# A change to a kernel

A Trainium2 kernel in Tile. Each change is traced through the code before it is run; then its result is given, and at the end why.

## The inputs

From the reference program:

~~~python
D_MODEL = 1024
BATCH = 1
SEQ = 1024
DEPTH = 1
DEC_BATCH = 8
DEC_SEQ = 1
PAST_LEN = 8192
PAGE_SIZE = 128
D_CONV = D_MODEL
CONV_A_WIDTH = 31
D_SSM = D_MODEL
SSM_HEAD_DIM = 64
SSM_HEADS = D_SSM // SSM_HEAD_DIM
SSM_GROUPS = 2
D_STATE = 128
SSM_CONV_WIDTH = 4
SSM_CHUNK = 128
D_XBC = D_SSM + 2 * SSM_GROUPS * D_STATE
D_MIX = D_CONV + D_SSM
D_IN = 2 * D_CONV + D_SSM + D_XBC + SSM_HEADS
D_FF = 2816
FFN_RES_WEIGHT = 0.5
NORM_EPS = 1e-5
kernel_name = "hybrid_conformerconv_ssd_macaron_step"
_first_inputs = setup_inputs
_narrow_inputs = setup_inputs
~~~

The reference program's inputs, by name, type and shape:

~~~text
x_prompt: float32 [1, 1024, 1024]
x_sample: float32 [8, 1, 1024]
state_conv_a: float32 [1, 8, 30, 1024]
state_conv_b: float32 [1, 8, 3, 1536]
state_ssm: float32 [1, 8, 16, 64, 128]
ffn1_norm: float32 [1, 1024]
ffn1_w_gate: float32 [1, 1024, 2816]
ffn1_w_up: float32 [1, 1024, 2816]
ffn1_w_down: float32 [1, 2816, 1024]
mix_norm: float32 [1, 1024]
w_in: float32 [1, 1024, 4624]
conv_dw_w: float32 [1, 31, 1024]
conv_dw_b: float32 [1, 1024]
conv_ln_g: float32 [1, 1024]
conv_ln_b: float32 [1, 1024]
ssm_conv_w: float32 [1, 4, 1536]
ssm_conv_b: float32 [1, 1536]
ssm_dt_bias: float32 [1, 16]
ssm_a_log: float32 [1, 16]
ssm_d: float32 [1, 16]
ssm_norm: float32 [1, 1024]
w_out: float32 [1, 2048, 1024]
ffn2_norm: float32 [1, 1024]
ffn2_w_gate: float32 [1, 1024, 2816]
ffn2_w_up: float32 [1, 1024, 2816]
ffn2_w_down: float32 [1, 2816, 1024]
final_norm: float32 [1024]
~~~

## The kernel

This version passes the check below. Parts that the changes do not touch are left out, as marked.

~~~python
import numpy as np
import concourse.bass as bass
import concourse.tile as tile
from concourse import mybir
F32 = mybir.dt.float32
F32R = mybir.dt.float32r
I32 = mybir.dt.int32
AF = mybir.ActivationFunctionType
ALU = mybir.AluOpType
P = 128
D_ = 1024
KT = 8
FF = 2816
NFT = FF // P
# ... lines 15 to 17 left out
WA = 31
WB = 4
EPS = 1e-5
NPR = 512
# ... lines 22 to 28 stand in the diff
_o = 0
for _n, _w in (
    ("ffn1_norm", 8), ("mix_norm", 8), ("ffn2_norm", 8), ("final_norm", 8),
    ("dw_w", 8 * WA), ("dw_b", 8), ("ln_g", 8), ("ln_b", 8),
    ("sc_w", 12 * WB), ("sc_b", 12), ("ssm_norm", 8), ("dskip", 8),
    ("dt_bias", 16), ("a_log", 16),
):
    _V[_n] = (_o, _w)
    _o += _w
# ... lines 38 to 43 stand in the diff
    n = 1
    for d in x.shape[1:]:
        n *= d
    return n
class Clock:
    def __init__(self):
        self.ready, self.used, self.late = {}, {}, []
    def at(self, name, eng):
        if name not in self.ready:
            return 0.0
        t, e = self.ready[name]
        return t + (eng.own if e is eng else LATENCY)
    def reuse(self, new, old):
        self.used[named(new)] = max(self.used.get(named(old), 0.0), self.ready.get(named(old), (0.0,))[0])
    def defer(self, eng, reads, write, fn):
        self.late.append((eng, [named(r) for r in reads], named(write), fn))
    def settle(self, reads, write):
        i = 0
        while i < len(self.late):
            eng, r, w, fn = self.late[i]
            if w in reads or w == write or write in r:
                self.late.pop(i)
                fn()
                i = 0
            else:
                i += 1
    def note(self, eng, reads, write, cost):
        self.settle(reads, write)
        s = max(eng.t, self.used.get(write, 0.0), self.at(write, eng))
        for r in reads:
            s = max(s, self.at(r, eng))
        e = s + cost
        eng.t = eng.free(s, e)
        self.ready[write] = (e, eng)
        for r in reads:
            self.used[r] = max(self.used.get(r, 0.0), e)
    def can(self, eng, names, now, tol, but=None):
        if eng.t > now + eng.ahead:
            return False
        lim = max(eng.t, now) + tol if eng.ahead else now - MARGIN
        for q in self.late:
            if q is but:
                break
            if q[2] in names:
                return False
        return all(self.at(n, eng) <= lim for n in names)
    def pump(self, now):
        again = True
        while again:
            again = False
            for q in self.late:
                if self.can(q[0], q[1] + [q[2]], now, 0.0, q):
                    self.late.remove(q)
                    q[3]()
                    again = True
                    break
class Eng:
    def __init__(self, clk, eng, cost, own, ahead):
        self.clk, self.eng, self.cost, self.own, self.ahead, self.t = clk, eng, cost, own, ahead, 0.0
    def free(self, s, e):
        return e
    def __getattr__(self, op):
        f = getattr(self.eng, op)
        def call(*a, **k):
            aps = [x for x in (*a, *k.values()) if hasattr(x, "shape")]
            out = k["out"] if "out" in k else a[0]
            self.clk.note(self, [named(x) for x in aps if x is not out], named(out), self.cost(op, aps, k))
            return f(*a, **k)
        return call
class Queue(Eng):
    line = 0.0
    def free(self, s, e):
        return s + 0.5
def cost_v(op, aps, k):
    return 0.07 + (0.0062 if op == "reciprocal" else 0.00104) * max(size(x) for x in aps) + 0.06 * any(hasattr(k.get(q), "shape") for q in ("scalar", "scalar1"))
class CostS:
    def __init__(self):
        self.table = None
    def __call__(self, op, aps, k):
        c = 0.095 + 0.00083 * size(k["out"]) + 0.0935 * sum(hasattr(k.get(q), "shape") for q in ("scale", "bias"))
# ... lines 124 to 138 left out
def body(tc, xt0, xt1, vec, tri, eye, hexp, wgu1, wgu2,
# ... lines 140 to 142 left out
    PS = bass.MemoryType.PSUM
    cons = tc.alloc_tile_pool(name="cons", bufs=1)
    wp = tc.alloc_tile_pool(name="wp", bufs=3)
# ... lines 146 to 148 left out
    pm = tc.alloc_tile_pool(name="pm", bufs=4, space=PS)
    px = tc.alloc_tile_pool(name="px", bufs=4, space=PS)
    dr = tc.alloc_tile_pool(name="dr", bufs=1, space=bass.MemoryType.DRAM)
    clk = Clock()
    V = Eng(clk, nc.vector, cost_v, 0.12, AHEAD_V)
    S = Eng(clk, nc.scalar, CostS(), 0.05, AHEAD_S)
    T = Eng(clk, nc.tensor, cost_t, 0.0, 0.0)
    D = Queue(clk, nc.sync, cost_d, 0.0, 0.0)
    A = Queue(clk, nc.scalar, cost_d, 0.0, 0.0)
    G = nc.gpsimd
    uid = [0]
    def store(out, in_):
        clk.defer(D, [in_], out, lambda: D.dma_start(out=out, in_=in_))
    def need(eng, *tiles, banks=0):
        return eng, [named(t) for t in tiles], banks
    def slot(n=SLOT, dt=F32, nm="s"):
        uid[0] += 1
        t = sp.tile([P, SLOT], dt, tag="slot", name=f"{nm}{uid[0]}")
        return t[:, :n]
    def tiny(n, nm="t", dt=F32, bufs=None):
        uid[0] += 1
        return tp.tile([P, n], dt, tag=f"tiny{nm}", name=f"{nm}{uid[0]}", bufs=bufs)
    banks = [[0.0, None] for _ in range(4)]
    def aux():
        uid[0] += 1
        t = px.tile([P, 512], F32, tag="aux", name=f"aux{uid[0]}")
        min((q for q in banks if q[1] is None), key=lambda q: q[0])[1] = t
        return t
    def drop(t):
        q = next(q for q in banks if q[1] is t)
        q[0], q[1] = clk.used.get(named(t), 0.0), None
# ... lines 180 to 197 stand in the diff
    def fmm(out, lhsT, rhs):
        T.matmul(out, lhsT, rhs, start=True, stop=True)
    def tr(out, in_, idn):
        T.transpose(out, in_, idn)
    vc = cons.tile([P, NV], F32, name="vc")
    D.dma_start(out=vc[:, :32], in_=vec[:, :32])
    def vv(nm, i=0, w=1):
        o = _V[nm][0] + i
        return vc[:, o:o + w]
# ... lines 207 to 215 left out
    def constants():
        D.dma_start(out=triu, in_=tri)
        D.dma_start(out=wdt_raw, in_=wdt)
        D.dma_start(out=sext[:, :WB - 1], in_=scb)
        yield need(S, wdt_raw)
        w3 = wdt_raw.rearrange("p (k m) -> p k m", k=KT)
        S.activation(out=wdt_hl[:, :, 0], in_=w3, func=AF.Copy)
        yield need(V, wdt_hl)
        V.tensor_tensor(out=wdt_hl[:, :, 1], in0=w3, in1=wdt_hl[:, :, 0].bitcast(F32), op=ALU.subtract)
        yield need(S, vc)
        S.activation(out=aneg, in_=vv("a_log", 0, 16), func=AF.Exp)
        yield need(V, aneg)
        V.tensor_scalar(out=aneg, in0=aneg, scalar1=-1.0, scalar2=None, op0=ALU.mult)
    uctx = cons.tile([P, KT, WA - 1], F32, name="uctx")
    xctx = cons.tile([P, 12, WB - 1], F32, name="xctx")
    hst = [cons.tile([P, 512], F32, name=f"hst{g}") for g in range(2)]
    xsp = [dr.tile([KT, P, NTOK[h]], F32, name=f"xsp{h}") for h in range(2)]
# ... lines 233 to 257 stand in the diff
        for k in range(nk):
            ah, al = acts[k]
            wh = hi[:, k * m:k * m + m]
            wl = lo[:, k * m:k * m + m]
            for j, (ww, aa) in enumerate(((wh, ah), (wh, al), (wl, ah))):
                for q, (c, n) in zip(ps, blocks or BLOCKS[h]):
                    T.matmul(q[:m, :n], ww, aa[:, c:c + n], start=k == 0 and j == 0, stop=k == nk - 1 and j == 2)
            if k % CHUNK == CHUNK - 1:
                run.step()
    def rsqrt_small(v, n):
# ... lines 268 to 270 left out
        V.tensor_scalar(out=t, in0=v.bitcast(I32), scalar1=1, scalar2=None, op0=ALU.logical_shift_right)
        V.tensor_scalar(out=y.bitcast(I32), in0=t, scalar1=-1, scalar2=0x5F3759DF, op0=ALU.mult, op1=ALU.add)
        for _ in range(3):
            V.scalar_tensor_tensor(out=a, in0=y, scalar=-0.5, in1=y, op0=ALU.mult, op1=ALU.mult)
            V.tensor_tensor(out=a, in0=a, in1=v, op=ALU.mult)
            V.scalar_tensor_tensor(out=y, in0=a, scalar=1.5, in1=y, op0=ALU.add, op1=ALU.mult)
# ... lines 277 to 284 left out
        V.tensor_scalar(out=v, in0=ps[:, :nch], scalar1=1.0 / dim, scalar2=EPS, op0=ALU.mult, op1=ALU.add)
        drop(ps)
        return rsqrt_small(v, nch)
    def spread(y, n):
        pb = [aux()]
# ... lines 290 to 295 left out
    def gather(pb, n, out, scale=1.0):
# ... lines 297 to 300 left out
    def rstd_task(acc, n, dim, out):
        yield need(T, acc, banks=1)
        y = rstd_stat(acc, n, dim)
        yield need(T, y, banks=1 + (n > NPR))
        pb = spread(y, n)
        yield need(S, *pb)
        gather(pb, n, out)
    def add_sq(acc, t, first):
# ... lines 309 to 312 left out
        S.activation(out=q, in_=t, func=AF.Square)
        clk.defer(V, [q], acc, lambda: V.tensor_tensor(out=acc, in0=acc, in1=q, op=ALU.add))
    def rms_task(st, h, gname, spill=None):
        n = NTOK[h]
        rs = slot(n, nm="rs")
        yield from rstd_task(st.acc, n, D_, rs)
        hn = []
        last = None
        for k in range(KT + 1):
            if k < KT:
                yield need(V, st.x[k], rs)
                t = slot(n, nm="hn")
                V.scalar_tensor_tensor(out=t, in0=st.x[k][:, :n], scalar=vv(gname, k), in1=rs, op0=ALU.mult, op1=ALU.mult)
                if spill:
                    store(spill[k], st.x[k][:, :n])
                st.x[k] = None
            if last is not None:
                yield need(S, last)
# ... lines 331 to 336 stand in the diff
        while len(st.x) < min(d + 2, KT):
            t = slot(NTOK[h], nm="x")
            D.dma_start(out=t, in_=src[len(st.x)])
# ... lines 340 to 350 stand in the diff
        def gate(f):
# ... lines 352 to 358 stand in the diff
            if late_norm:
                for q, o, r in each(ps, h, t, st.rs):
                    V.tensor_tensor(out=o, in0=q, in1=r, op=ALU.mult)
                S.activation(out=t, in_=t, func=AF.Silu)
            else:
                for q, o in each(ps, h, t):
                    S.activation(out=o, in_=q, func=AF.Silu)
            return ps
        def up(f):
            def go(w):
                cur["u"] = mmt(h)
                mm3(cur["u"], w, st.hn, h, KT)
            def post():
                t = cur.pop(("t", f))
                for q, o in each(cur.pop("u"), h, t):
                    V.tensor_tensor(out=o, in0=o, in1=q, op=ALU.mult)
                if late_norm:
                    V.tensor_tensor(out=t, in0=t, in1=st.rs, op=ALU.mult)
                hs[f] = split(t, h)
# ... lines 378 to 394 stand in the diff
                    add_sq(st.acc, st.x[d], d == 0)
# ... lines 396 to 402 stand in the diff
            c, m = ((0, TAIL), (TAIL, n - TAIL))[b]
            def go(w):
                if b == 0:
                    kept[d] = w
                cur["d"] = [mmt(1)[0]]
                mm3(cur["d"], kept[d], [hs[f0 + i] for i in range(nf)], h, nf, blocks=((c, m),))
            def post():
                o = st.x[d][:, c:c + m]
                V.scalar_tensor_tensor(out=o, in0=cur["d"][0][:, :m], scalar=0.5, in1=o, op0=ALU.mult, op1=ALU.add)
                if d == 0:
                    st.acc = slot(m, nm="acc")
# ... lines 414 to 422 stand in the diff
                out += [gate(done), up(done)]
                done += 1
            if last and gi == len(groups) - 1:
                out += [end(d, b) for b in range(2) for d in range(KT)]
            else:
                out += [down(gi, d) for d in range(KT)]
        return out
    def win_units(h, st, mx):
        def ready():
            return st.hn is not None
        n = NTOK[h]
        cur = {}
        def mmul(m, post):
# ... lines 436 to 442 stand in the diff
                for q, o in each(cur.pop(KT + i), h, sg):
                    S.activation(out=o, in_=q, func=AF.Sigmoid)
            def post_a():
                sg = cur["sg"]
# ... lines 447 to 449 left out
                else:
                    S.activation(out=u[:, :WA - 1], in_=uctx[:, i, :], func=AF.Copy)
                for q, o, r in each(cur.pop(i), h, u[:, WA - 1:], sg):
                    V.tensor_tensor(out=o, in0=r, in1=q, op=ALU.mult)
                if h == 0:
                    S.activation(out=uctx[:, i, :], in_=u[:, NPR:NPR + WA - 1], func=AF.Copy)
                else:
                    store(ca_p[i], u[:, NPR:NPR + WA - 1])
                mx.u.append(u)
            return [mmul(KT + i, post_b), mmul(i, post_a)]
        def dtu():
            def go(w):
                ps = cur["dt"] = mmt(h)
                for k, (ah, al) in enumerate(st.hn):
                    both = wdt_hl[:, k].rearrange("p j m -> p (j m)")
                    for j, (ww, aa) in enumerate(((both, ah), (both[:, :HEADS], al))):
                        for q, (c, w) in zip(ps, BLOCKS[h]):
                            T.matmul(q[:ww.shape[-1], :w], ww, aa[:, c:c + w], start=k == 0 and j == 0,
                                     stop=k == KT - 1 and j == 1)
                    run.step()
            def post():
# ... lines 471 to 477 stand in the diff
                r = slot(SLOT, nm="xr")
                if h == 0:
                    G.memset(r[:, :WB - 1], 0.0)
                else:
                    S.activation(out=r[:, :WB - 1], in_=xctx[:, i, :], func=AF.Copy)
                for q, o in each(ps, h, r[:, WB - 1:]):
                    S.activation(out=o, in_=q, func=AF.Copy)
                if h == 0:
                    S.activation(out=xctx[:, i, :], in_=r[:, NPR:NPR + WB - 1], func=AF.Copy)
                    S.activation(out=sext[:, WB - 1, i, :], in_=r[:, NPR + WB - 1:NPR + WB - 1 + NS], func=AF.Copy)
                else:
                    store(cb_p[i], r[:, NPR:NPR + WB - 1])
                run.add([taps(i, r)], True)
            return mmul(24 + i, post)
        def taps(i, r):
            yield need(S, r)
            y = slot(n, nm="xc")
            S.activation(out=y[:, :NPR], in_=r[:, :NPR], func=AF.Identity, scale=vv("sc_w", i * WB), bias=vv("sc_b", i))
# ... lines 496 to 504 left out
            for k in range(1, WB):
                yield need(V, y)
                V.scalar_tensor_tensor(out=y[:, :NPR], in0=r[:, k:k + NPR], scalar=vv("sc_w", i * WB + k),
                                       in1=y[:, :NPR], op0=ALU.mult, op1=ALU.add)
            del r
            yield need(S, y)
            S.activation(out=y, in_=y, func=AF.Silu)
# ... lines 512 to 515 left out
        def zu(i):
            def post():
                z = slot(n, nm="z")
                for q, o in each(cur.pop(16 + i), h, z):
                    S.activation(out=o, in_=q, func=AF.Silu)
                store(zsp[h][i], z)
                mx.z += 1
                if i == KT - 1:
                    st.hn = None
            return mmul(16 + i, post)
        out = []
        for i in range(KT):
            out += glu(i)
        out.append(dtu())
# ... lines 530 to 538 stand in the diff
                if j == 0:
                    reload(st, h, xsp[h], d)
                cur["p"] = mmt(h)
                mm3(cur["p"], w, mx.ysh if j else mx.yah, h, KT)
            def post():
                for q, o in each(cur["p"], h, st.x[d]):
                    V.tensor_tensor(out=o, in0=q, in1=o, op=ALU.add)
                if j:
# ... lines 547 to 562 stand in the diff
        nch = NCH + (h == 0)
        w = nch * HEADS
        yield need(T, mx.dtT, banks=1)
        ps = aux()
# ... lines 567 to 576 left out
        V.tensor_tensor(out=c3(x), in0=p4[:, :, 0], op=ALU.add,
                        in1=vv("dt_bias", 0, 16)[:, None, :].to_broadcast([P, nch, HEADS]))
        yield need(V, x)
        V.tensor_tensor(out=c3(x), in0=c3(x), in1=p4[:, :, 1], op=ALU.add)
        drop(ps)
        yield need(V, x)
        e = tl("de")
        V.scalar_tensor_tensor(out=e, in0=x, scalar=-1.0, in1=x, op0=ALU.mult, op1=ALU.max)
        yield need(S, e)
        S.activation(out=e, in_=e, func=AF.Exp, scale=-1.0)
        yield need(V, e)
        q = tl("dq")
        V.tensor_scalar(out=q, in0=e, scalar1=2.0, scalar2=None, op0=ALU.add)
# ... lines 590 to 592 left out
        V.tensor_tensor(out=e, in0=e, in1=q, op=ALU.mult)
        yield need(V, e)
        V.tensor_tensor(out=q, in0=e, in1=e, op=ALU.mult)
        yield need(V, q)
        p = tl("dp")
        V.tensor_scalar(out=p, in0=q, scalar1=1.0 / 17, scalar2=None, op0=ALU.mult)
# ... lines 599 to 601 left out
        V.tensor_scalar(out=x, in0=x, scalar1=0.0, scalar2=None, op0=ALU.max)
        V.scalar_tensor_tensor(out=p, in0=p, scalar=1.0, in1=e, op0=ALU.add, op1=ALU.mult)
        yield need(V, p)
        mx.dt = tl("dt")
        V.scalar_tensor_tensor(out=mx.dt, in0=p, scalar=2.0, in1=x, op0=ALU.mult, op1=ALU.add)
        yield need(V, mx.dt)
        mx.a = tl("da")
        V.tensor_tensor(out=c3(mx.a), in0=c3(mx.dt), op=ALU.mult,
                        in1=aneg[:, None, :].to_broadcast([P, nch, HEADS]))
        mx.dtT = None
        W = NCH * HEADS
        yield need(T, mx.a, banks=1)
# ... lines 614 to 618 left out
        S.activation(out=acsT[:W], in_=ps[:W, :P], func=AF.Copy)
        store(acsd[h].rearrange("c h t -> (c h) t"), acsT[:W])
        mx.cd = tiny(W, "cd", bufs=1)
        S.activation(out=mx.cd, in_=ps[:, P:P + W], func=AF.Copy)
        drop(ps)
        yield need(T, acsT, banks=1)
# ... lines 625 to 627 left out
        mx.acs = tiny(W, "acs", bufs=1)
        S.activation(out=mx.acs, in_=ps[:, :W], func=AF.Copy)
        drop(ps)
        yield need(V, mx.acs)
        mx.dte = tiny(W, "dte", bufs=1)
        V.tensor_tensor(out=mx.dte, in0=mx.cd, in1=mx.acs, op=ALU.subtract)
        yield need(S, mx.dte)
        S.activation(out=mx.dte, in_=mx.dte, func=AF.Exp)
        S.activation(out=mx.cd, in_=mx.cd, func=AF.Exp)
    def ssd_steps(h, mx):
        def loads(k):
# ... lines 639 to 645 left out
            if h or c:
                ee = rp.tile([P, 4, P], F32, tag="ee", name=f"ee{h}{k}")
                for j in range(2):
                    src = acsd[h][c, g * 8:g * 8 + 8].rearrange("(t j) i -> j t i", j=2)[j]
                    D.dma_start(out=ee[j * HD:(j + 1) * HD], in_=src[None].to_broadcast([HD, 4, P]))
            return ab, ee
        def chunk(k, ab, ee):
# ... lines 653 to 709 left out
            src = yp
# ... lines 711 to 721 left out
            else:
                yield need(V, yo, ee)
                src = slot(512, nm="t1")
# ... lines 725 to 746 left out
    def sample_steps(mx):
        n = NTOK[0]
        o = NCH * HEADS
        yield need(T, mx.dt, mx.a, banks=1)
        ps = aux()
        for j, src in enumerate((mx.dt, mx.a)):
# ... lines 753 to 764 left out
        pb = aux()
# ... lines 766 to 769 left out
        S.activation(out=bc[:NS], in_=pb[:NS], func=AF.Copy)
# ... lines 771 to 780 left out
        S.activation(out=da.rearrange("p (t b) -> p t b", t=KT), in_=ps3[:, :, 1], func=AF.Exp)
# ... lines 782 to 789 left out
        todo = [(g, bh, t) for g in range(2) for bh in range(2) for t in range(g * 4, g * 4 + 4)]
# ... lines 791 to 833 left out
        mx.ya = []
# ... lines 835 to 887 left out
        mx.sum = acc
    def ln_steps(h, mx):
# ... lines 890 to 892 left out
        mx.sum = None
        yield need(T, acc, banks=1 + (h == 0))
        mu = slot(n, nm="mu")
        pb = [aux()]
# ... lines 897 to 912 left out
        rs = slot(n, nm="rs")
# ... lines 914 to 921 left out
    def gate_steps(h, mx):
# ... lines 923 to 941 left out
        for g in range(2):
            rs = slot(n, nm="rs")
# ... lines 944 to 948 left out
    def mix_tasks(h, mx, other):
# ... lines 950 to 960 left out
        def gate():
            yield lambda: mx.ssd_done and (h == 1 or mx.sample_done)
            del mx.xs[KT:]
            yield from gate_steps(h, mx)
            mx.gate_done = True
            yield lambda: other.ffns > h and mx.ya_ready
            mx.ysh = []
            for i in range(KT):
                yield need(S, mx.xs[i])
                mx.ysh.append(split(mx.xs[i], h))
                mx.xs[i] = None
            mx.ys_ready = True
# ... lines 973 to 983 left out
    def final_task(st, acc, yt, c, n, direct=False):
        yield need(T, acc, banks=1)
        y = rstd_stat(acc, n, D_)
        yield need(T, y, banks=1 + (n > NPR))
        pb = spread(y, n)
        rs = pb[0][:, :min(n, NPR)]
        if not direct:
            rs = slot(n, nm="rs")
# ... lines 992 to 1001 left out
    class Runner:
        def __init__(self):
            self.tasks = []
            self.first = []
        def add(self, gens, urgent=False):
            (self.first if urgent else self.tasks).extend([None, g] for g in gens)
        def one(self, tol):
            for tasks in (self.first, self.tasks):
                for tk in tasks:
                    q = tk[0]
                    if callable(q) and not q():
                        continue
                    if isinstance(q, tuple) and not (clk.can(q[0], q[1], T.t, tol) and spare(q[2], T.t)):
                        continue
# ... lines 1016 to 1021 left out
        def step(self):
            clk.pump(T.t)
            while self.one(0.0) or self.one(TOL):
                clk.pump(T.t)
        def until(self, ready):
            tries = 0
            while not ready():
                self.step()
# ... lines 1030 to 1070 stand in the diff
        m.dt_done = m.ssd_done = m.sample_done = m.gate_done = m.ya_ready = m.ys_ready = False
    run = Runner()
    def act(fn):
        return ("act", fn)
# ... lines 1075 to 1086 stand in the diff
        sb.x = []
        for k in range(KT):
            t = slot(NTOK[1], nm="x")
            D.dma_start(out=t, in_=xt1[k])
            sb.x.append(t)
    def first_norm_b():
        load_b()
        def go():
            sb.acc = slot(NTOK[1], nm="acc")
            for k in range(KT):
                yield need(S, sb.x[k])
                add_sq(sb.acc, sb.x[k], k == 0)
            yield from rms_task(sb, 1, "ffn1_norm")
        run.add([go()])
    prog = f1a[:6] + [act(first_norm_b)] + f1a[6:] + [start_norm(sa, 0, "mix_norm")] + f1b[:LEAD]
    prog += [act(lambda: run.add(mix_tasks(0, mx[0], sb)))] + win_units(0, sa, mx[0])
# ... lines 1103 to 1112 stand in the diff
        sa.rs = slot(n, nm="rs")
        sa.late = True
        raw = wp.tile([P, 1024], F32, tag="raw", name="wr0", bufs=RAWS)
# ... lines 1116 to 1130 stand in the diff
            sa.hn.append(split_scaled(sa.x[k], 0, vv("ffn1_norm", k)))
            if k < 2:
                c = slice(k * 512, (k + 1) * 512)
                S.activation(out=hi[:, c], in_=raw[:, c], func=AF.Copy)
                V.tensor_tensor(out=lo[:, c], in0=raw[:, c], in1=hi[:, c].bitcast(F32), op=ALU.subtract)
            if k > 1:
                clk.settle([named(sa.acc)], None)
                add_sq(sa.acc, sa.x[k - 2], k == 2)
        ws = {0: (hi, lo), 1: parts(1, raws.pop(1))}
        for k in (KT - 2, KT - 1):
            add_sq(sa.acc, sa.x[k], False)
        clk.settle([named(ws[1][1])], None)
        clk.settle([named(sa.acc)], None)
        def first_norm():
            yield from rstd_task(sa.acc, n, D_, sa.rs)
# ... lines 1146 to 1174 stand in the diff
        for _ in final_task(sb, sb.acc, yt1, TAIL, NTOK[1] - TAIL, direct=True):
            pass
        while clk.late:
# ... lines 1178 to 1184 stand in the diff
SAMPLE_LATE = True
CHUNK = 1
AHEAD_V = 1.3
# ... lines 1188 to 1191 left out
def prep(inputs):
# ... lines 1193 to 1196 left out
    def tT(a):
        return np.ascontiguousarray(a.T.reshape(-1, P, a.shape[0]))
# ... lines 1199 to 1201 left out
    def cols(v):
        return v.reshape(-1, P).T
    parts = [cols(g[n]) for n in ("ffn1_norm", "mix_norm", "ffn2_norm", "final_norm")]
    parts.append(g["conv_dw_w"].T.reshape(KT, P, WA).transpose(1, 0, 2).reshape(P, -1))
    parts += [cols(g[n]) for n in ("conv_dw_b", "conv_ln_g", "conv_ln_b")]
# ... lines 1207 to 1216 left out
    for i in (1, 2):
        gt = ktile(g[f"ffn{i}_w_gate"])
        up = ktile(g[f"ffn{i}_w_up"])
        d[f"wgu{i}"] = np.ascontiguousarray(np.stack([gt, up], 2))
        d[f"wd{i}"] = ktile(g[f"ffn{i}_w_down"])
    d["win"] = ktile(g["w_in"][:, :36 * P])
    wdt = g["w_in"][:, 36 * P:]
    d["wdt"] = np.ascontiguousarray(wdt.reshape(KT, P, HEADS).transpose(1, 0, 2).reshape(P, -1))
    d["wout"] = ktile(g["w_out"]).reshape(KT, P, 2, 1024)
# ... lines 1226 to 1229 left out
OUTS = {
    "yt0": (KT, P, NTOK[0]), "yt1": (KT, P, NTOK[1]),
# ... lines 1232 to 1234 left out
def post(r):
    y0 = r["yt0"].reshape(D_, -1).T
    y1 = r["yt1"].reshape(D_, -1).T
    c = np.ascontiguousarray
    return (
        c(np.concatenate([y0[:NPR], y1], 0)[None]),
        c(y0[NPR:][:, None, :]),
        c(r["ca_p"].reshape(D_, WA - 1).T[None, None]),
        c(r["cb_p"].reshape(-1, WB - 1).T[None, None]),
        c(r["st_p"].T.reshape(HEADS, HD, P)[None, None]),
        c(r["ca_s"].reshape(D_, WA - 1, NS).transpose(2, 1, 0)[None]),
        c(r["cb_s"].transpose(3, 1, 2, 0).reshape(NS, WB - 1, -1)[None]),
        c(r["st_s"].transpose(2, 1, 0, 3).reshape(NS, HEADS, HD, P)[None]),
    )
# ... lines 1249 to 1255 stand in the diff
        args[k] = nc.dram_tensor(k, a.shape, mybir.dt.from_np(a.dtype), kind="ExternalInput").ap()
    for k, s in OUTS.items():
        args[k] = nc.dram_tensor(k, s, F32, kind="ExternalOutput").ap()
# ... lines 1259 to 1261 left out
    return post({k: np.array(r.results[0][k]) for k in OUTS})
~~~

## The check

Each version is built for the chip and then run in the instruction-level simulator with its race detector on. The run must end, and the outputs must be finite and agree with the reference within bounds. A version can fail by a data race, a semaphore race, a deadlock, NaN or inf, wrong values, a read of memory that it has not written, or a refusal by the build. The simulator fills memory that was never written with NaN and refuses most reads of bytes that still belong to an earlier tile. Tile gives a tile its slot at its first write; tiles of one tag take their slots in the order in which the code first writes them, while other ready work may be reordered; a deadlock over slots is found when the kernel is built. The race detector takes semaphore waits and drains, with what follows from them, as order. Queue order serves between TensorE's matmuls and transposes, except in the row-tile case below; on another engine it does not order a compute instruction's write after an earlier compute instruction's read, whatever the distance. It also counts as data races, when nothing orders them, two engines on one PSUM bank and 32-partition quadrant, reads included; two matmuls from different row tiles of one tiling mode into one bank and quadrant; and two Pool instructions in which different Q7 cores both read or both write the same 16 partitions, the cores being counted from each operand's start partition. A wait on an engine's compute instruction covers its earlier compute instructions. Most reads of SBUF or PSUM bytes last written under another tensor's name are refused, padding included.

## Change 1, to the kernel above

~~~diff
--- before.py
+++ after.py
@@ -22,7 +22,7 @@
 NTOK = (NPR + NS, NPR)
 BLOCKS = (((0, 260), (260, 260)), ((0, 512),))
 GROUPS = (6, 5, 5, 6)
-GROUPS_LAST = (6, 6, 6, 4)
+GROUPS7 = (3, 4, 4, 4, 3, 4)
 SLOT = 552
 NCH = 4
 _V = {}
@@ -38,6 +38,12 @@
 NV = _o
 class State:
     pass
+class Unit:
+    def __init__(self, src, cols, go, post, ready, own=False, fill=None, free=1):
+        self.src, self.cols, self.go, self.post, self.ready = src, cols, go, post, ready
+        self.own, self.fill = own, fill
+        self.free = free if fill else int(src is not None)
+        self.rings = 1 if fill else 2 * (src is not None and not own)
 def named(x):
     return (getattr(x, "tensor", None) or x).name
 def size(x):
@@ -180,18 +186,15 @@
     def spare(n, now):
         return sum(q[1] is None and q[0] <= now for q in banks) >= n
     mms = []
+    def bank():
+        uid[0] += 1
+        t = pm.tile([P, 512], F32, tag="mm", name=f"mm{uid[0]}")
+        if len(mms) >= 4:
+            clk.reuse(t, mms.pop(0))
+        mms.append(t)
+        return t
     def mmt(h, side=False):
-        uid[0] += 1
-        if side:
-            return [aux() for _ in BLOCKS[h]]
-        out = []
-        for b in range(len(BLOCKS[h])):
-            t = pm.tile([P, 512], F32, tag="mm", name=f"mm{uid[0]}_{b}")
-            if len(mms) >= 4:
-                clk.reuse(t, mms.pop(0))
-            mms.append(t)
-            out.append(t)
-        return out
+        return [aux() if side else bank() for _ in BLOCKS[h]]
     def each(ps, h, *tiles):
         for q, (c, n) in zip(ps, BLOCKS[h]):
             yield (q[:, :n], *(t[:, c:c + n] for t in tiles))
@@ -233,25 +236,19 @@
     zsp = [dr.tile([KT, P, NTOK[h]], F32, name=f"zsp{h}") for h in range(2)]
     acsd = [dr.tile([NCH, HEADS, P], F32, name=f"acsd{h}") for h in range(2)]
     bcd = dr.tile([4, NS, P], F32, name="bcd")
-    def split(t, h):
-        n = NTOK[h]
+    def split(t, h, n=None):
+        n = n or NTOK[h]
         hi = slot(n, F32R, "hi")
         lo = slot(n, F32R, "lo")
         S.activation(out=hi, in_=t[:, :n], func=AF.Copy)
         clk.defer(V, [t, hi], lo, lambda: V.tensor_tensor(out=lo, in0=t[:, :n], in1=hi.bitcast(F32), op=ALU.subtract))
         return hi, lo
-    def split_scaled(t, h, scale, late=False):
+    def split_scaled(t, h, scale):
         n = NTOK[h]
         hi = slot(n, F32R, "hi")
         lo = slot(n, F32R, "lo")
         S.activation(out=hi, in_=t[:, :n], func=AF.Copy, scale=scale)
-        def rest():
-            V.scalar_tensor_tensor(out=lo, in0=t[:, :n], scalar=scale, in1=hi.bitcast(F32), op0=ALU.mult,
-                                   op1=ALU.subtract)
-        if late:
-            clk.defer(V, [t, hi], lo, rest)
-        else:
-            rest()
+        V.scalar_tensor_tensor(out=lo, in0=t[:, :n], scalar=scale, in1=hi.bitcast(F32), op0=ALU.mult, op1=ALU.subtract)
         return hi, lo
     def mm3(ps, w, acts, h, nk, m=P, blocks=None):
         hi, lo = w
@@ -331,6 +328,35 @@
                 hn.append(split(last, h))
             last = t
         st.hn = hn
+    def norm7(st, h, gname, rs, whole):
+        n = NTOK[h]
+        m = n // 2
+        st.hn7, tt = [None] * KT, []
+        for k in range(KT // 2):
+            ts = []
+            for j in (k, k + KT // 2):
+                yield need(V, st.x[j], rs)
+                t = slot(n, nm="hn")
+                V.scalar_tensor_tensor(out=t, in0=st.x[j][:, :n], scalar=vv(gname, j), in1=rs, op0=ALU.mult, op1=ALU.mult)
+                yield need(S, t)
+                st.hn7[j] = split(t, h, n if whole or j > k else m)
+                ts.append(t)
+            up, dn = ts
+            a, b = slot(n, nm="t12"), slot(n, nm="t34")
+            yield need(V, up, dn)
+            V.tensor_tensor(out=a[:, :m], in0=up[:, m:], in1=up[:, :m], op=ALU.subtract)
+            V.tensor_tensor(out=b[:, :m], in0=dn[:, m:], in1=up[:, m:], op=ALU.subtract)
+            yield need(V, a)
+            V.tensor_tensor(out=a[:, m:], in0=dn[:, m:], in1=a[:, :m], op=ALU.subtract)
+            yield need(V, a)
+            V.tensor_tensor(out=b[:, m:], in0=dn[:, :m], in1=a[:, m:], op=ALU.subtract)
+            both = []
+            for t in (a, b):
+                yield need(S, t)
+                both.append(split(t, h))
+            tt.append(both)
+            del ts, up, dn, a, b, t
+        st.tt = tt
     def reload(st, h, src, d):
         if d == 0:
             st.x = []
@@ -340,11 +366,11 @@
             st.x.append(t)
     def always():
         return True
-    def ffn_units(h, st, wgu, wd, late_norm=False, rows=None, last=None):
-        groups = GROUPS_LAST if last else GROUPS
+    def ffn_units(h, st, wgu, wd, late_norm=False, rows=None, last=None, plain=None):
+        groups = GROUPS if plain is None else GROUPS7
         starts = [sum(groups[:g]) for g in range(len(groups))]
         def ready():
-            return st.hn is not None and st.normed
+            return st.hn is not None
         n = NTOK[h]
         hs = {}
         cur = {}
@@ -352,7 +378,7 @@
             def go(w, side=False):
                 cur["g", f] = mmt(h, side)
                 mm3(cur["g", f], w, st.hn, h, KT)
-            return (wgu[f][:, 0, :], 1024, go, lambda: post_gate(f), ready)
+            return Unit(wgu[f][:, 0, :], 1024, go, lambda: post_gate(f), ready)
         def post_gate(f):
             t = cur["t", f] = slot(n, nm="sg")
             ps = cur.pop(("g", f))
@@ -378,17 +404,21 @@
                 if f == NFT - 1:
                     st.hn = None
                     st.ffns += 1
-            return (wgu[f][:, 1, :], 1024, go, post, ready)
+            return Unit(wgu[f][:, 1, :], 1024, go, post, ready)
         def down(gi, d):
             f0, nf = starts[gi], groups[gi]
             def go(w):
                 if rows is not None and gi == 0:
                     reload(st, h, rows, d)
-                cur["d"] = mmt(h)
+                side = cur["side"] = plain is not None and h == 0 and spare(2, T.t)
+                cur["d"] = mmt(h, side)
                 mm3(cur["d"], w, [hs[f0 + i] for i in range(nf)], h, nf)
             def post():
                 for q, o in each(cur["d"], h, st.x[d]):
                     V.scalar_tensor_tensor(out=o, in0=q, scalar=0.5, in1=o, op0=ALU.mult, op1=ALU.add)
+                if cur["side"]:
+                    for q in cur["d"]:
+                        drop(q)
                 if gi == len(groups) - 1:
                     if d == 0:
                         st.acc = slot(n, nm="acc")
@@ -396,7 +426,7 @@
                 if d == KT - 1:
                     for i in range(nf):
                         hs.pop(f0 + i)
-            return (wd[d][:, f0 * P:(f0 + nf) * P], nf * P, go, post, always)
+            return Unit(wd[d][:, f0 * P:(f0 + nf) * P], nf * P, go, post, always)
         kept = {}
         def end(d, b):
             f0, nf = starts[-1], groups[-1]
@@ -414,9 +444,114 @@
                 add_sq(st.acc, o, d == 0)
                 if d == KT - 1 and b == 0:
                     last(c, m)
-            return (None if b else wd[d][:, f0 * P:(f0 + nf) * P], nf * P, go, post, always, True)
+            return Unit(None if b else wd[d][:, f0 * P:(f0 + nf) * P], nf * P, go, post, always, own=True)
+        def seven(f):
+            m = n // 2
+            c = {}
+            def prod(j, pb, new):
+                def acts():
+                    if j in (1, 2, 3):
+                        o = m if j == 3 else 0
+                        return [[t[:, o:o + m] for t in st.hn7[k + 4 * (j > 1)]] for k in range(4)]
+                    o = m if j in (4, 6) else 0
+                    return [[t[:, o:o + m] for t in both[j in (4, 7)]] for both in st.tt]
+                def go(w):
+                    if new:
+                        c[pb] = bank()
+                    hi, lo = w
+                    for k, (ah, al) in enumerate(acts()):
+                        wh, wl = hi[:, k * P:(k + 1) * P], lo[:, k * P:(k + 1) * P]
+                        for i, (ww, aa) in enumerate(((wh, ah), (wh, al), (wl, ah))):
+                            T.matmul(c[pb][:, :m], ww, aa, start=new and k + i == 0, stop=k == 3 and i == 2,
+                                     skip_group_check=True)
+                        run.step()
+                return go
+            def add(a, b, op=ALU.subtract):
+                t = slot(512, nm="ws")
+                clk.defer(V, [a, b], t, lambda: V.tensor_tensor(out=t, in0=a, in1=b, op=op))
+                return t
+            def fill(j):
+                def go(raw):
+                    if j == 1:
+                        c["g"] = raw
+                    if j == 5:
+                        g, u = c["g"], raw
+                        c["u"] = u
+                        c[5] = add(u[:, :512], u[:, 512:], ALU.add)
+                        c[6] = add(c[5], g[:, :512])
+                        c[3] = add(g[:, 512:], c[6])
+                        c[7] = add(g[:, :512], u[:, :512])
+                    if j in (1, 2):
+                        return c["g"][:, (j - 1) * 512:j * 512]
+                    return c.pop("u")[:, 512:] if j == 4 else c.pop(j)
+                return go
+            def copy(pb, nm, o):
+                if nm not in c:
+                    c[nm] = slot(2 * m, nm=nm)
+                S.activation(out=c[nm][:, o:o + m], in_=c[pb][:, :m], func=AF.Copy)
+            def post(j):
+                if j == 1:
+                    copy("x", "pa", 0)
+                elif j == 5:
+                    copy("y", "pa", m)
+                elif j == 2:
+                    c["t"] = slot(n, nm="sg")
+                    V.tensor_tensor(out=c["t"][:, :m], in0=c.pop("z")[:, :m], in1=c["pa"][:, :m], op=ALU.add)
+                elif j == 6:
+                    copy("x", "pb", 0)
+                elif j == 3:
+                    t = c["t"]
+                    V.tensor_tensor(out=t[:, m:], in0=c.pop("y")[:, :m], in1=c["pb"][:, :m], op=ALU.add)
+                    S.activation(out=t, in_=t, func=AF.Silu)
+                elif j == 7:
+                    V.tensor_tensor(out=c["pb"][:, m:], in0=c["x"][:, :m], in1=c.pop("pa")[:, m:], op=ALU.add)
+                else:
+                    t = c.pop("t")
+                    V.tensor_tensor(out=t[:, :m], in0=t[:, :m], in1=c.pop("x")[:, :m], op=ALU.mult)
+                    V.tensor_tensor(out=t[:, m:], in0=t[:, m:], in1=c.pop("pb")[:, m:], op=ALU.mult)
+                    hs[f] = split(t, h)
+                    c.clear()
+                    if f == NFT - 1:
+                        st.hn = st.hn7 = st.tt = None
+                        st.ffns += 1
+            def unit(j, pb, new=False):
+                src = {1: wgu[f][:, 0, :], 5: wgu[f][:, 1, :]}.get(j)
+                return Unit(src, 1024, prod(j, pb, new), lambda: post(j), lambda: st.tt is not None, fill=fill(j),
+                            free=2 * (j == 4))
+            return {1: unit(1, "x", True), 5: unit(5, "y", True), 2: unit(2, "z", True), 6: unit(6, "x"),
+                    3: unit(3, "y"), 7: unit(7, "x"), 4: unit(4, "x")}
+        def sevens():
+            out, todo, old = [], [], None
+            ends = {f0 + nf - 1: gi for gi, (f0, nf) in enumerate(zip(starts, groups))}
+            def downs(k):
+                for _ in range(min(k, len(todo))):
+                    out.append(todo.pop(0))
+            for f in range(plain, NFT):
+                u = seven(f)
+                out.append(u[1])
+                if old:
+                    out.append(old[7])
+                out.extend((u[5], u[2]))
+                if old:
+                    out.append(old[4])
+                    if f - 1 in ends:
+                        todo += [down(ends[f - 1], d) for d in range(KT)]
+                out.extend((u[6], u[3]))
+                left = min(e for e in ends if e >= f) - f + 1
+                downs(-(-len(todo) // left))
+                old = u
+            out.append(old[7])
+            downs(len(todo))
+            return out + [old[4]]
         out = []
         done = 0
+        if plain is not None:
+            for f in range(plain):
+                out += [gate(f), up(f)]
+            out += sevens()
+            if last:
+                return out + [end(d, b) for b in range(2) for d in range(KT)]
+            return out + [down(len(groups) - 1, d) for d in range(KT)]
         for gi, (f0, nf) in enumerate(zip(starts, groups)):
             want = min(NFT, f0 + nf + 1)
             while done < want:
@@ -436,7 +571,7 @@
             def go(w):
                 cur[m] = mmt(h)
                 mm3(cur[m], w, st.hn, h, KT)
-            return (win[m], 1024, go, post, ready)
+            return Unit(win[m], 1024, go, post, ready)
         def glu(i):
             def post_b():
                 sg = cur["sg"] = slot(n, nm="sig")
@@ -471,7 +606,7 @@
                 mx.dtT = slot(n, nm="dtT")
                 for q, o in each(cur.pop("dt"), h, mx.dtT):
                     S.activation(out=o[:2 * HEADS], in_=q[:2 * HEADS], func=AF.Copy)
-            return (None, 0, go, post, ready)
+            return Unit(None, 0, go, post, ready)
         def xbc(i):
             def post():
                 ps = cur.pop(24 + i)
@@ -530,9 +665,8 @@
         out += [xbc(i) for i in range(12)]
         out += [zu(i) for i in range(KT)]
         return out
-    def wout_units(h, st, mx, late_norm=None):
+    def wout_units(h, st, mx):
         n = NTOK[h]
-        hn = []
         cur = {}
         def unit(d, j):
             def go(w):
@@ -547,16 +681,12 @@
                     if d == 0:
                         st.acc = slot(n, nm="acc")
                     add_sq(st.acc, st.x[d], d == 0)
-                    if late_norm:
-                        hn.append(split_scaled(st.x[d], h, vv(late_norm, d), True))
                 if d == KT - 1:
-                    if j and late_norm:
-                        st.hn, st.normed = hn, False
                     if j:
                         mx.ysh = None
                     else:
                         mx.yah = None
-            return (wout[d][:, j, :], 1024, go, post, lambda: (mx.ya_ready, mx.ys_ready)[j])
+            return Unit(wout[d][:, j, :], 1024, go, post, lambda: (mx.ya_ready, mx.ys_ready)[j])
         return [unit(d, j) for j in range(2) for d in range(KT)]
     def dt_steps(h, mx):
         n = NTOK[h]
@@ -1030,41 +1160,47 @@
                 T.t += 0.1
                 tries += 1
                 assert tries < 10000, (self.first, self.tasks)
-    raws_used, parts_used = [], []
+    raws_used, parts_used = [], dict(hi=[], lo=[])
     def weights(i):
-        src, cols = units[i][0], units[i][1]
-        if src is None:
-            return None
+        u = units[i]
         raw = wp.tile([P, 1024], F32, tag="raw", name=f"wr{i}", bufs=RAWS)
         if len(raws_used) >= RAWS:
             old = raws_used.pop(0)
             clk.reuse(raw, old)
         raws_used.append(raw)
-        D.dma_start(out=raw[:, :cols], in_=src)
+        D.dma_start(out=raw[:, :u.cols], in_=u.src)
         return raw
     def parts(i, raw):
+        u = units[i]
+        if u.fill:
+            a = u.fill(raw)
+            w = ring("hi" if halves[0] % 2 else "lo", f"ww{i}")
+            halves[0] += 1
+            hi, lo = w[:, :512], w[:, 512:]
+            clk.defer(S, [a], hi, lambda: S.activation(out=hi, in_=a, func=AF.Copy))
+            clk.defer(V, [a, hi], lo, lambda: V.tensor_tensor(out=lo, in0=a, in1=hi.bitcast(F32), op=ALU.subtract))
+            return hi, lo
         if raw is None:
             return None
-        cols = units[i][1]
-        if len(units[i]) > 5:
+        cols = u.cols
+        if u.own:
             hi, lo = slot(cols, F32R, "wh"), slot(cols, F32R, "wl")
         else:
-            hi, lo = ring_parts(i)
+            hi, lo = ring("hi", f"wh{i}"), ring("lo", f"wl{i}")
         S.activation(out=hi[:, :cols], in_=raw[:, :cols], func=AF.Copy)
         clk.defer(V, [raw, hi], lo, lambda: V.tensor_tensor(out=lo[:, :cols], in0=raw[:, :cols],
                                                             in1=hi[:, :cols].bitcast(F32), op=ALU.subtract))
         return hi, lo
-    def ring_parts(i):
-        hi = wp.tile([P, 1024], F32R, tag="hi", name=f"wh{i}")
-        lo = wp.tile([P, 1024], F32R, tag="lo", name=f"wl{i}")
-        if len(parts_used) >= 3:
-            for t, old in zip((hi, lo), parts_used.pop(0)):
-                clk.reuse(t, old)
-        parts_used.append((hi, lo))
-        return hi, lo
+    halves = [0]
+    def ring(tag, nm):
+        t = wp.tile([P, 1024], F32R, tag=tag, name=nm)
+        if len(parts_used[tag]) >= 3:
+            clk.reuse(t, parts_used[tag].pop(0))
+        parts_used[tag].append(t)
+        return t
     sa, sb = State(), State()
     sa.ffns = sb.ffns = 0
-    sa.normed = sb.normed = True
+    sa.tt = sb.tt = None
     mx = [State(), State()]
     for m in mx:
         m.u, m.xs, m.xn, m.z, m.dtT = [], [None] * 12, 0, 0, None
@@ -1075,12 +1211,12 @@
     f1a = ffn_units(0, sa, wgu1, wd1, late_norm=True)
     f1b = ffn_units(1, sb, wgu1, wd1, rows=xt1)
     f2a = ffn_units(0, sa, wgu2, wd2, rows=xsp[0])
-    f2b = ffn_units(1, sb, wgu2, wd2, late_norm=True,
+    f2b = ffn_units(1, sb, wgu2, wd2, plain=0,
                     last=lambda c, m: run.add([final_task(sb, sb.acc, yt1, c, m)]))
     def late_norm_b():
         rs = slot(NTOK[1], nm="rs")
         yield from rstd_task(sb.acc, NTOK[1], D_, rs)
-        sb.rs, sb.normed = rs, True
+        yield from norm7(sb, 1, "ffn2_norm", rs, False)
     def start_norm(st, h, g):
         return act(lambda: run.add([rms_task(st, h, g, spill=xsp[h])], True))
     def load_b():
@@ -1103,10 +1239,10 @@
     prog += f1b[LEAD:]
     prog += [start_norm(sb, 1, "mix_norm")] + wout_units(0, sa, mx[0])
     prog += [start_norm(sa, 0, "ffn2_norm"), act(lambda: run.add(mix_tasks(1, mx[1], sa)))] + win_units(1, sb, mx[1])
-    prog += f2a[:-8] + wout_units(1, sb, mx[1], "ffn2_norm")
+    prog += f2a[:-8] + wout_units(1, sb, mx[1])
     prog += [act(lambda: run.add([late_norm_b()], True))] + f2a[-8:]
     prog += [act(lambda: run.add([final_task(sa, sa.acc, yt0, 0, NTOK[0])]))] + f2b
-    units = [u for u in prog if u[0] is None or not isinstance(u[0], str)]
+    units = [u for u in prog if isinstance(u, Unit)]
     with tc.manual_schedule():
         n = NTOK[0]
         sa.acc, sa.x, sa.hn = slot(n, nm="acc"), [slot(n, nm="x") for _ in range(KT)], []
@@ -1116,15 +1252,17 @@
         hi = wp.tile([P, 1024], F32R, tag="hi", name="wh0")
         lo = wp.tile([P, 1024], F32R, tag="lo", name="wl0")
         raws_used.append(raw)
-        parts_used.append((hi, lo))
+        parts_used["hi"].append(hi)
+        parts_used["lo"].append(lo)
         S.activation(out=dummy, in_=ones[:, :1], func=AF.Copy)
         for k in range(KT):
             D.dma_start(out=sa.x[k], in_=xt0[k])
             if k < 2:
-                D.dma_start(out=raw[:, k * 512:(k + 1) * 512], in_=units[0][0][:, k * 512:(k + 1) * 512])
+                D.dma_start(out=raw[:, k * 512:(k + 1) * 512], in_=units[0].src[:, k * 512:(k + 1) * 512])
             if k == 4:
                 raws = {1: weights(1)}
         raws[2] = weights(2)
+        loaded = 2
         D.dma_start(out=ident, in_=eye)
         D.dma_start(out=vc[:, 32:], in_=vec[:, 32:])
         for k in range(KT):
@@ -1146,29 +1284,39 @@
             sa.late = False
             yield from constants()
         run.add([first_norm()], True)
-        i = 0
+        i, made, held = 0, 1, 1
         for u in prog:
-            if isinstance(u[0], str):
+            if isinstance(u, tuple):
                 u[1]()
                 continue
             if ws[i] is not None:
                 clk.settle([named(ws[i][1])], None)
-            for j in range(max(raws, default=i + 2) + 1, min(i + RAWS + 1, len(units))):
-                raws[j] = weights(j)
-            if i + 2 < len(units):
-                ws[i + 2] = parts(i + 2, raws.pop(i + 2))
-            run.until(u[4])
+            while True:
+                j = loaded + 1
+                while j < len(units) and units[j].src is None:
+                    j += 1
+                if j < len(units) and held < (RAWS if units[j].fill else RAWS - 1):
+                    raws[j], loaded, held = weights(j), j, held + 1
+                    continue
+                j = made + 1
+                if j < len(units) and j <= i + 6 and (j <= loaded or units[j].src is None) and (
+                        sum(v.rings for v in units[i:j + 1]) <= 6):
+                    ws[j], made = parts(j, raws.pop(j, None)), j
+                    held -= units[j].free
+                    continue
+                break
+            run.until(u.ready)
             if i == 2:
-                u[2](ws.pop(i), True)
+                u.go(ws.pop(i), True)
                 run.until(lambda: not sa.late)
                 for v in units[:2]:
-                    v[3]()
-                for q in u[3]():
+                    v.post()
+                for q in u.post():
                     drop(q)
             else:
-                u[2](ws.pop(i))
+                u.go(ws.pop(i))
                 if i > 2:
-                    u[3]()
+                    u.post()
             i += 1
         run.until(lambda: not run.tasks and not run.first)
         clk.settle([named(yt1)], None)
@@ -1178,7 +1326,7 @@
             clk.late.pop(0)[3]()
     for p_ in (dr, px, pm, tp, rp, sp, wp, cons):
         p_.release()
-SLOTS = 63
+SLOTS = 70
 LEAD = 4
 RAWS = 4
 TAIL = 256
@@ -1249,7 +1397,7 @@
 def kernel(**inputs):
     import concourse.bacc as _bacc
     from concourse.bass_utils import run_bass_kernel_spmd as _run
-    nc = _bacc.Bacc("TRN2", target_bir_lowering=False, num_devices=1)
+    nc = _bacc.Bacc("TRN2", target_bir_lowering=False, num_devices=1, dynamic_dma_scratch_size=1024)
     arrays = {k: np.ascontiguousarray(v) for k, v in prep(inputs).items()}
     args = {}
     for k, a in arrays.items():
~~~

### Trace

1. The diff, hunk by hunk.
- `GROUPS7 = (3, 4, 4, 4, 3, 4)` replaces `GROUPS_LAST`.
- `class Unit` replaces tuples: `rings`, `free`, `own`, `fill`.
- `bank()` takes one PSUM tile of tag `mm`; `mmt` calls it.
- `split` takes a width; `split_scaled` loses its late form.
- `norm7` makes `hn7` and `tt` from `st.x`, in tag `slot`.
- `ffn_units` gains `plain`; `down` may use aux banks.
- `seven` and `sevens`: seven half products for each f over banks x, y, z, with weight sums in `slot` tiles.
- `win_units`, `wout_units`: Unit wrapping; the late split is gone.
- `parts`, `ring`: fill units put hi and lo in the two halves of one ring tile, both writes deferred.
- `f2b` uses `plain=0`; `late_norm_b` calls `norm7`.
- The main loop counts `loaded`, `made`, `held`.
- `SLOTS` goes from 63 to 70; the DMA scratch becomes 1024.

2. Group bounds. 3+4+4+4+3+4 = 22 = `NFT`; `ends` holds f = 2, 6, 10, 14, 18, 21. At f=3, `todo` has 8 downs and `left` is 4, so 2 per f through f=6. At f=19, 20, 21 the counts are 3, 3, 2. The last group is left to `end`. No group is skipped.

3. Is the algebra right? Take A = [[G1,G2],[U1,U2]] and B = [[up left, up right],[dn left, dn right]]. `a[:, :m]` is T1 = B12-B11, `a[:, m:]` is T2 = B22-T1, `b[:, :m]` is T3 = B22-B12, and `b[:, m:]` is B21-T2 = -T4. The weights are c[5] = U1+U2, c[6] = c[5]-G1, c[3] = G2-c[6], c[7] = G1-U1. Bank x holds P1, then P1+P6, then +P7, then -P4 through the negated T4. Bank y holds P5, then P5+P3. `t[:, :m]` becomes P1+P2 and `t[:, m:]` becomes y + pb = P1+P6+P5+P3, the two gate halves. `pb[:, m:]` is P1+P6+P7+P5 and final x is P1+P6+P7-P4, the two up halves. All four agree with the product.

4. PSUM. `start=new and k + i == 0` sets the flag only on the first matmul into x, y or z. The Trainium skill's page "PSUM — Partial Sum Buffer" says that `first_mm` clears bits over the bank and that later matmuls accumulate where bits are set; `last_mm` changes nothing. Products 6, 7, 4 therefore add onto x, and each group has its own bank. For a middle f the order is u1, old7, u5, u2, old4. Live banks peak at old x, x, y, z = 4, which is the pool. The kernel's long-lived `slot` tiles already rely on free slots being picked in any order, so u5 need not wait for old x. At downs only x is live, with one block for h=1.

5. Raw tiles. Unit 4 frees 2; units 1 and 5 free 0. At u5 of f+1 the held tiles are g, u, g', and the test `held < RAWS` is 3 < 4, so u' loads, and old4 follows before more are needed. A down loads with g and u held, 2 < 3. The last f has no successor and old4 releases its pair before `end`. The `raw` tag does not lock.

6. `norm7` widths. For j = k only `m` columns are split, and product 1 reads columns 0 to 255 of it. Products 2 and 3 read `hn7[k + 4]`, split to 512. `t12` and `t34` are written across all 512 columns before `split(t, h)`. `st.x` stays in place for the downs, and `rows` is None for f2b. This closes.

7. Weight parts for a fill unit. The lines are `hi, lo = w[:, :512], w[:, 512:]`, then `clk.defer(S, [a], hi, ...)`, then `clk.defer(V, [a, hi], lo, ...)`. `named(x)` yields the tensor's name, so hi and lo both give the name `ww{i}`. The queue `late` holds entry Q1 = (S, reads a, write ww) and Q2 = (V, reads a and ww, write ww). Does Q1 issue before Q2?

8. Trip by hand for the first fill unit, product 1 at f=0. `clk.settle([named(ws[i][1])], None)` meets Q1, since its write is in `reads`. It does `self.late.pop(i)` and then `fn()`. The wrapper `call` runs `self.clk.note(...)` before `return f(*a, **k)`. `note` starts with `self.settle(reads, write)`, here reads [a] and write ww. Q2 is still in `late`, and `w == write` holds for it. Q2 is popped and its `fn()` runs inside Q1's note. Its own nested settle finds no Q1, for it is already popped, so `V.tensor_tensor(out=lo, in0=a, in1=hi.bitcast(F32), ...)` is traced now. Only after that returns does Q1 reach `f` and trace the activation writing hi.

9. Could `pump` take another path and avoid this? `pump` does `self.late.remove(q)` then `q[3]()`, so the same nested settle meets Q2. Q2 cannot be picked before Q1 by `can`, as `q[2] in names` stops it, but the nested settle does not ask `can`. A settle for `a` as a write also reaches Q1 or Q2 with the same result or a legal one: if Q2 is popped first, its reads contain ww and Q1 is run, which is fine. That needs Q1 not to be met first, yet Q1 stands before Q2 in the list and reads the same `a`. Every path meets Q1 first.

10. Why did the old form not suffer? There hi and lo were separate tiles `wh` and `wl`, and S was issued at once with only lo deferred. The deferred `acc` additions in `add_sq` are reversed by the same nesting, but sums commute. Here the order matters: lo depends on hi.

11. Consequence. Tile tracks order from the traced order, so the Vector subtraction becomes the first access of `ww{i}`. Its output gives the tile a slot in tag `hi` or `lo`, and it reads columns 0 to 511, which nothing has written under the name `ww`. The ring slots have by then held `wh` or `wl` tiles, so those bytes belong to an earlier tile. The activation comes afterwards as a write after read. This happens in every fill unit.

12. Remaining places. `cur["side"]` is false for f2a (`plain` None) and f2b (h = 1). `units[0].src` serves the prologue. The `sp` and other pool sums cannot be formed, since their lines are left out; `SLOTS` adds 7 × 2208 = 15456 bytes and the scratch falls from 16 KiB to 1 KiB.

13. Weighing. Algebra, banks and raw counting hold. The nested settle puts the reading subtraction ahead of the writing activation on every schedule. The expected first failure is a refused read of bytes in `ww` not yet written; wrong values would be the alternative if nothing guarded such reads.

Verdict before the run: it reads memory that it has not written, or goes out of bounds (chance of passing: 6 in 100).

### Result

The version read memory that it had not written, or went out of bounds.

~~~text
RuntimeError: Attempt to read data for sbuf tensor ws1564_18691 (id: 1990) accessed memory that's potentially conflicting with
  - hi1477_17770 (line 172, 
~~~

## Trying a fix

The refused read is of `ws1564_18691`, a weight sum from `add`, not of `ww`. Its bytes still conflict with `hi1477_17770`; the message is cut after "line 172,". The mechanism is that of step 8, on another clause. `fill(5)` queues `c[5]`, `c[6]`, `c[3]`; `c[6]` reads `c[5]`. Popping the writer of `c[5]` calls `note`, whose `settle` finds its write in `c[6]`'s reads (`write in r`) and traces `c[6]` first, which likewise pulls `c[3]` and the weight copies forward. The deferred chains set this off. A repair can let a deferred entry settle only entries queued before it. Doing that in `Clock` covers the sums and `ww`; `settle`, `pump` and the final drain all pop entries.

~~~diff
--- before.py
+++ after.py
@@ -64,4 +64,10 @@
     def defer(self, eng, reads, write, fn):
         self.late.append((eng, [named(r) for r in reads], named(write), fn))
+    def take(self, i):
+        fn = self.late[i][3]
+        rest = self.late[i + 1:]
+        del self.late[i:]
+        fn()
+        self.late += rest
     def settle(self, reads, write):
         i = 0
@@ -69,6 +75,5 @@
             eng, r, w, fn = self.late[i]
             if w in reads or w == write or write in r:
-                self.late.pop(i)
-                fn()
+                self.take(i)
                 i = 0
             else:
@@ -100,6 +105,5 @@
             for q in self.late:
                 if self.can(q[0], q[1] + [q[2]], now, 0.0, q):
-                    self.late.remove(q)
-                    q[3]()
+                    self.take(self.late.index(q))
                     again = True
                     break
@@ -1324,5 +1328,5 @@
             pass
         while clk.late:
-            clk.late.pop(0)[3]()
+            clk.take(0)
     for p_ in (dr, px, pm, tp, rp, sp, wp, cons):
         p_.release()
~~~

While an entry is traced, `late` holds only what was queued before it, so producers precede `c[6]`, `c[3]` and both halves of `ww`; later entries return afterwards, and no deferred function queues another. Tile count and space stay the same. The new trace order may shift slot releases in `slot`, `raw` and the rings, where a deadlock could show, and wrong values could have been hidden. The algebra and the bank count checked in steps 3 and 4 make a pass likelier. Chance of passing: 77 in 100.

The patched version deadlocked.

~~~text
DeadlockException: Deadlock detected!
Tile wr531_22575 (needed by I-22576, InstDMACopy from kernel.py::121) is waiting for a slot of tag 'raw' of pool 'wp' (bufs=4); all of that tag's slots are held by wr519_22365, wr528_22533, wr529_22568, wr530_22570.
If the tiles on a line above must be live at the same time, raise bufs= for their tag or give some of them another tag.
  line 1411, in kernel: with tile.TileContext(nc) as tc:
~~~

### A second try, on top of the first

The run gets past the refused read and now deadlocks at build, so the first fault no longer shows. By count `f2b` starts at unit 334: 519 is the last u, 527 the last product 4, 528 to 531 are `end` weights. `parts(527)` lowers `held` by 2 and `parts(528)` by 1, although their reads of `wr519` and likely `wr528` still wait in `late`. With 529 and 530 also loaded, `weights(531)` is traced while all four slots still await reads traced after it. The fault is that `held -= units[j].free` counts a slot free when its reader is queued. The repair must count such tiles and trace their readers before a load that needs the slot; raising `RAWS` would also raise the load limit.

~~~diff
--- before.py
+++ after.py
@@ -1290,4 +1290,5 @@
         run.add([first_norm()], True)
         i, made, held = 0, 1, 1
+        spent, loans = [], []
         for u in prog:
             if isinstance(u, tuple):
@@ -1301,4 +1302,7 @@
                     j += 1
                 if j < len(units) and held < (RAWS if units[j].fill else RAWS - 1):
+                    spent = [s for s in spent if any(s in q[1] for q in clk.late)]
+                    while held + len(spent) >= RAWS:
+                        clk.settle([], spent.pop(0))
                     raws[j], loaded, held = weights(j), j, held + 1
                     continue
@@ -1306,4 +1310,9 @@
                 if j < len(units) and j <= i + 6 and (j <= loaded or units[j].src is None) and (
                         sum(v.rings for v in units[i:j + 1]) <= 6):
+                    if j in raws:
+                        (loans if units[j].fill else spent).append(named(raws[j]))
+                    if units[j].fill and units[j].free:
+                        spent += loans[:2]
+                        del loans[:2]
                     ws[j], made = parts(j, raws.pop(j, None)), j
                     held -= units[j].free
~~~

Before each load, `held` plus the spent tiles with queued readers is at most three, so a fourth slot has all its reads traced. The loop ends, since `held` is already below `RAWS`. Readers forced early may take ring or `slot` tiles sooner; the window of six rings bounds the first, and about 60 of 70 `slot` tiles seem live near unit 527. Wrong values or a race in the simulator, not reached in this try, remain possible. Chance of passing: 75 in 100.

The patched version passed the check.

The patched version, not run on a chip, passes build and simulator together; the second patch was not run without the first. "The run gets past the refused read" was not shown by the first try: its deadlock stopped the build, before the simulator. The later pass bears it out. The patch cures both faults and keeps the change. It gives up some deferral, since `clk.settle([], spent.pop(0))` can trace readers early.

## Why change 1 failed

The deciding rule for the first fault, refusal of bytes that belong to an earlier tile, comes from the check; the reversal comes from the code. In the earlier kernel's splits `lo` alone was deferred, and `hi` was issued at once.

A chip would be harmed: the subtraction is issued ahead of its producer, so it takes stale bytes.

For the second fault, which stopped the first try and not change 1's own build, the rule is that a tile's slot is free once its reads are done; here, under `tc.manual_schedule()`, those reads were traced after the load that needed the slot, and the build deadlocked. The earlier loop settled `ws[i]` before it loaded as far as unit i + `RAWS`, so unit i's slot had no read left to trace.

The trace in hindsight. The forecast of the failure was right. Step 8 decided it: a younger entry overtakes. The trace applied this to `ww{i}` and missed the chain c[5], c[6], c[3], so step 13's "refused read of bytes in `ww`" names the wrong tile. By the code, the reversal in `ww{i}` is a second instance; the message does not show it.

Step 5's "The `raw` tag does not lock" came true for change 1, whose build ended, but its count does not support it: the count took tiles as free when their readers were only queued, and the tag locked in the first try, once the order was repaired.

Step 2's "`ends` holds f = 2, 6, 10, 14, 18, 21" is false: the sums give 17, not 18. The downs thus go 3, 3, 2 at f=15 to 17 and 2 each at f=18 to 21. No group is skipped, so the verdict does not turn on it.

To carry over. When a change makes deferred operations depend on one another, follow the queue's flush recursively and check whether emitting a producer can emit its younger consumer first; test every such chain, not just the first found. Before a load that needs a buffer, see that the buffer's readers have been issued and are not merely queued.
